# A change to a kernel

A Trainium2 kernel in raw Bass. Each change is traced through the code before it is run; then its result is given, and at the end why.

## The inputs

From the reference program:

~~~python
D_MODEL = 1024
BATCH = 1
SEQ = 1024
DEPTH = 2
DEC_BATCH = 8
DEC_SEQ = 8
PAST_LEN = 8192
PAGE_SIZE = 128
N_EVEN = (DEPTH + 1) // 2
N_ODD = DEPTH // 2
HG_HEADS = 4
HG_KDIM = 128
HG_VDIM = D_MODEL // 2 // HG_HEADS
HG_QDIM = HG_HEADS * HG_KDIM
HG_WIDTH = HG_HEADS * HG_VDIM
MLA_HEADS = 4
QK_NOPE = 128
QK_ROPE = 64
V_HEAD = 128
Q_LORA = 384
KV_LORA = 256
LAT_DIM = KV_LORA + QK_ROPE
MLA_WIDTH = MLA_HEADS * V_HEAD
MLA_SCALE = (QK_NOPE + QK_ROPE) ** -0.5
ROPE_THETA = 10000.0
Q_BLOCK = 128
NEG_BIG = -1e30
TINY = 1e-30
GLA_HEADS = 4
GLA_KEY = D_MODEL // 2
GLA_VAL = D_MODEL
GLA_HK = GLA_KEY // GLA_HEADS
GLA_HV = GLA_VAL // GLA_HEADS
GATE_RANK = 16
GATE_TAU = 16.0
D_FF = 4 * D_MODEL
CHUNK = 64
EPS = 1e-6
EVEN_SPLIT = [HG_QDIM, HG_QDIM, HG_WIDTH, HG_WIDTH, Q_LORA, KV_LORA, QK_ROPE]
EVEN_COLS = sum(EVEN_SPLIT)
ODD_SPLIT = [GLA_KEY, GLA_KEY, GLA_VAL, GLA_VAL, GATE_RANK]
ODD_COLS = sum(ODD_SPLIT)
kernel_name = 'hybrid_hgrn2_mla_gla_decode_step'
~~~

The reference program's inputs, by name, type and shape:

~~~text
x_prompt: float32 [1, 1024, 1024]
x_sample: float32 [8, 8, 1024]
cache_mla: float32 [1, 640, 128, 320]
state_hgrn: float32 [1, 8, 4, 128, 128]
state_gla: float32 [1, 8, 4, 128, 256]
page_table: int32 [8, 64]
norm_mix: float32 [2, 1024]
norm_mlp: float32 [2, 1024]
norm_final: float32 [1024]
w_in_even: float32 [1, 1024, 2752]
lower_bounds: float32 [1, 512]
hgrn_norm: float32 [1, 128]
q_norm: float32 [1, 384]
w_uq: float32 [1, 384, 768]
kv_norm: float32 [1, 256]
w_uk: float32 [1, 4, 256, 128]
w_uv: float32 [1, 4, 256, 128]
w_out_even: float32 [1, 1024, 1024]
w_in_odd: float32 [1, 1024, 3088]
w_alpha2: float32 [1, 16, 512]
b_alpha: float32 [1, 512]
gla_norm: float32 [1, 256]
w_out_odd: float32 [1, 1024, 1024]
w_up: float32 [2, 1024, 4096]
w_down: float32 [2, 4096, 1024]
~~~

## The kernel

This version passes the check below. Parts that the changes do not touch are left out, as marked.

~~~python
import math
from contextlib import ExitStack
import numpy as np
import concourse.bass as bass
from concourse import mybir
F32 = mybir.dt.float32
F32R = mybir.dt.float32r
I32 = mybir.dt.int32
ACT = mybir.ActivationFunctionType
ALU = mybir.AluOpType
AX = mybir.AxisListType
P = 128
D = 1024
KD = D // P
SEQ = 1024
NB, TS = 8, 8
NS = NB * TS
T = SEQ + NS
# ... lines 19 to 68 left out
def mm3(pe, out, w_hi, w_lo, x_hi, x_lo, first, last, onto=False):
# ... lines 70 to 78 left out
def load_stage(nc, K, following):
# ... lines 80 to 82 left out
    with Stage(nc, "load") as s:
# ... lines 84 to 101 left out
        def _(pool):
            pool.memset(K.ones[:], 1.0)
            pool.memset(K.eps[:], EPS)
            with nc.allow_non_contiguous_dma(reason="a column of each norm weight, once"):
                for n, w in enumerate([K.norm_mix[0], K.norm_mlp[0], K.norm_mix[1], K.norm_mlp[1]]):
# ... lines 107 to 123 left out
        def copy_out(eng, copy, half, copied):
            for tile in range(TILES):
                n = rows(tile)
                eng.wait_ge(turned, 2 * tile + half + 1)
                copy(K.xT[:, 4 * half:4 * half + 4, tile * P:tile * P + n], tp[2 * (tile % 2) + half][:, :, 0:n]
# ... lines 129 to 138 left out
def store_stage(nc, K):
    with Stage(nc, "store") as s:
        y, sq = s.sb("y", [P, 4, D]), s.sb("sq", [P, D])
        mean, root, rstd = s.sb("mean", [P, 9]), s.sb("root", [P, 9]), s.sb("rstd", [P, 9])
# ... lines 143 to 153 left out
        def _(pe):
            for tile in range(TILES):
                if tile >= 4:
                    pe.wait_ge(normed, tile - 3)
                for k in range(KD):
                    last = pe.transpose(tp[tile % 4][0:rows(tile), k * P:(k + 1) * P],
                                        K.xT[:, k, tile * P:tile * P + rows(tile)], K.ident[:])
                last.then_inc(turned, 1)
        @block.scalar
        def _(act):
            for tile in range(TILES):
# ... lines 165 to 168 left out
                act.activation(sq[0:n], tp[tile % 4][0:n], ACT.Square, accum_out=mean[0:n, tile:tile + 1]).then_inc(squared, 1)
                act.wait_ge(squared, tile + 1)
                act.activation(root[0:n, tile:tile + 1], mean[0:n, tile:tile + 1], ACT.Sqrt, scale=1.0 / D,
                               bias=K.eps[0:n, 0:1]).then_inc(rooted, 1)
        @block.vector
        def _(dve):
            dve.wait_ge(weight_in, 16)
            for tile in range(TILES):
                n = rows(tile)
                dve.wait_ge(rooted, tile + 1)
                dve.reciprocal(rstd[0:n, tile:tile + 1], root[0:n, tile:tile + 1]).then_inc(inverted, 1)
# ... lines 180 to 193 left out
class Norm:
    SUMS = [(0, 512), (512, 512), (1024, NS)]
    REST = KD - 1
    def __init__(self, s, K, sq, own=None):
        self.K, self.sq, self.own = K, sq, own
# ... lines 199 to 201 left out
        self.mean_in, self.logged, self.rstd_ready = s.sem("mean_in"), s.sem("logged"), s.sem("rstd_ready")
    def act_square(self, act):
        act.activation(self.sq, self.K.xT[:, self.REST, :], ACT.Square).then_inc(self.squared, 1)
    def dve_add(self, dve):
        dve.wait_ge(self.squared, 1)
        dve.tensor_tensor(self.K.acc[:], self.K.acc[:], self.sq, ALU.add).then_inc(self.added, 1)
    def pe(self, pe, parts):
# ... lines 209 to 212 left out
        for c in parts:
            t0, tn = self.SUMS[c]
            if c == 2:
                pe.wait_ge(self.logged, 1)
            out = self.psum[c % 2][:, 0:tn]
            pe.matmul(out, self.K.ones[:], self.K.acc[:, t0:t0 + tn], start=True, stop=True).then_inc(self.mean_in, 1)
    def act_rstd(self, act, before_last=None):
        for c, (t0, tn) in enumerate(self.SUMS):
# ... lines 221 to 223 left out
            act.activation(self.rstd[:, t0:t0 + tn], self.psum[c % 2][:, 0:tn], ACT.Ln,
                           scale=1.0 / D, bias=self.K.eps[:, 0:1]).then_inc(self.logged, 1)
        act.wait_ge(self.logged, len(self.SUMS))
        act.activation(self.rstd[:], self.rstd[:], ACT.Exp, scale=-0.5).then_inc(self.rstd_ready, 1)
class SquaresAhead:
    def __init__(self, s, K, sq):
        self.K, self.sq = K, sq
        self.squared, self.added = s.sem("ahead_squared"), s.sem("ahead_added")
    def square(self, act, k):
        if k >= 3:
            act.wait_ge(self.added, k - 2)
        out = self.sq[:, k % 2, :] if k else self.K.acc[:]
        act.activation(out, self.K.xT[:, k, :], ACT.Square).then_inc(self.squared, 1)
    def add(self, dve, k):
        dve.wait_ge(self.squared, k + 1)
        if k >= 2:
            dve.wait_ge(self.added, k - 1)
        dve.tensor_tensor(self.K.acc[:], self.K.acc[:], self.sq[:, k % 2, :], ALU.add).then_inc(self.added, 1)
def split_x(K, norm, x_hi, x_lo):
    def high(act, k, done):
        act.activation(x_hi[:, k, :], K.xT[:, k, :], ACT.Copy, scale=K.norms[:, norm, k:k + 1]).then_inc(done, 1)
    def low(dve, k, done):
        dve.scalar_tensor_tensor(out=x_lo[:, k, :], in0=K.xT[:, k, :], scalar=K.norms[:, norm, k:k + 1],
# ... lines 247 to 269 left out
    for c, (t0, tn) in chunks:
# ... lines 271 to 275 left out
    for c, (t0, tn) in chunks:
        pe.matmul(bank[c][:, 0:tn], w_lo[:, k, :], x_hi[:, k, t0:t0 + tn], start=False, stop=False)
    pe.wait_ge(xlo_done, k + 1)
    for c, (t0, tn) in chunks:
        yield pe.matmul(bank[c][:, 0:tn], w_hi[:, k, :], x_lo[:, k, t0:t0 + tn], start=False, stop=(k == KD - 1))
def first_two_groups(pe, bank, w, x_hi, x_lo, first, xhi_done, xlo_done, summed, norm):
    LAG = 3
    SUMS_AT, LAST_SUM_AT = (5, 7) if norm.own is None else (7, 7)
    for step in range(KD + LAG):
        if step < KD:
            for last in high_first(pe, bank[0], list(enumerate(CHUNKS)), *w(0), x_hi, x_lo, step, first, xhi_done, xlo_done):
# ... lines 287 to 291 left out
        if k >= 0:
            if k == 0:
                pe.wait_ge(first.lo_done, 2)
            for c, (t0, tn) in enumerate(CHUNKS):
# ... lines 296 to 303 left out
def mlp_stage(nc, K, name, norm, w_up, w_down, following):
# ... lines 305 to 307 left out
    at = {p: n for n, p in enumerate(PRODUCTS)}
# ... lines 309 to 315 left out
    step_up = {s: i for i, s in enumerate(UP)}
    step_down = {s: STEPS_UP + i for i, s in enumerate(DOWN)}
# ... lines 318 to 321 left out
    with Stage(nc, name) as s:
# ... lines 323 to 329 left out
        sq = ev[:, 0:4, :].rearrange("p (a b) t -> p a (b t)", a=2)
        rstd = K.acc
        X = [s.ps(f"X{i}", [P, 2, 512]) for i in range(2)]
        Y, Z = s.ps("Y", [P, 2, 512]), s.ps("Z", [P, 2, 512])
        ahead = SquaresAhead(s, K, sq)
        done = s.sem("done")
        raw_in = [s.sem(f"raw_in{i}") for i in range(4)]
# ... lines 337 to 339 left out
        last_squared, last_added, mean_in, logged, rstd_ready = (s.sem(n) for n in (
            "last_squared", "last_added", "mean_in", "logged", "rstd_ready"))
# ... lines 342 to 350 left out
        def up_blocks(m):
            u0, u1 = (raw[(2 * m + j) % 4].rearrange("p (k two n) -> p k two n", two=2, n=P) for j in range(2))
            return u0[:, :, 0, :], u0[:, :, 1, :], u1[:, :, 0, :], u1[:, :, 1, :]
# ... lines 354 to 358 left out
        def up_sums():
            return [sums[:, i, :].rearrange("p (k n) -> p k n", n=P) for i in range(2)]
        def down_sums(v):
            return [sums[:, i, (v % 2) * 2 * P:(v % 2 + 1) * 2 * P].rearrange("p (k n) -> p k n", n=P) for i in range(2)]
        def source(i):
            if i < STEPS_UP:
                g, p = UP[i]
                (a11, a12, a21, a22), (s1, s2) = up_blocks(g), up_sums()
# ... lines 367 to 370 left out
            return {1: a11, 2: a12, 6: s2, 5: s1, 7: a21, 3: s2, 4: a22}[p], {6: 4 * g + 2, 5: 4 * g + 1, 7: 4 * g + 3,
                                                                              3: 4 * g + 4}.get(p, 0)
# ... lines 373 to 378 left out
            if i < STEPS_UP:
                return i - SLOTS_UP + 1
            if i < STEPS_UP + SLOTS_DOWN:
                return STEPS_UP - SLOTS_UP + (i - STEPS_UP) // 2 + 1
            return i - SLOTS_DOWN + 1
        def two(ap):
            return ap.rearrange("p (c t) -> p c t", c=2)
        def mean_bank(c):
            return Z[:, c, :] if c < 2 else Y[:, 1, 512 - NS:512]
        def read_x(bank):
            return bank[:, :, 0:C]
        def x_part(k, half):
            return K.xT[:, k, half * HALF:(half + 1) * HALF]
        def w_norm(k):
            return K.norms[:, norm, k:k + 1]
        def a_form(b, n):
            return [f[:, n, 2 * (b % 2):2 * (b % 2) + 2, :] for f in (f_hi, f_lo, lo_plain)]
# ... lines 396 to 414 left out
        def _(sp):
            def load_up(t):
# ... lines 417 to 419 left out
                sp.dma_start(raw[i].rearrange("p (k n) -> p k n", n=P), up_v[:, :, t * P:(t + 1) * P]).then_inc(raw_in[i], 16)
            def load_down(v):
# ... lines 422 to 426 left out
                sp.dma_start(down_raw(v).rearrange("p (f n) -> p f n", n=2 * P),
                             down_v[:, 4 * b:4 * b + 4, g * 2 * P:(g + 1) * 2 * P]).then_inc(raw_in[1 + v % 3], 16)
# ... lines 429 to 481 left out
        def _(act):
            def w_high(i):
                src, sums_needed = source(i)
                if i < STEPS_UP:
                    m, p = UP[i]
                    if p == 1:
                        if m:
                            act.wait_ge(raw_in[2 * m % 4], 16 * (2 * m // 4 + (2 * m % 4 > 0)))
                    if p == 4:
                        act.wait_ge(raw_in[(2 * m + 1) % 4], 16 * ((2 * m + 1) // 4 + 1))
                else:
                    v, p = DOWN[i - STEPS_UP]
                    if p == 1:
                        act.wait_ge(raw_in[1 + v % 3], 16 * (PAIRS // 2 + v // 3 + 1))
                if sums_needed:
                    act.wait_ge(summed, sums_needed)
# ... lines 498 to 506 stand in the diff
                        act.activation(f_hi[:, n, kt, :], x_part(k, half), ACT.Copy, scale=w_norm(k)).then_inc(xhi_done, 1)
                    else:
                        act.wait_ge(taken, {5: 2 * kt + 1, 6: 2 * kt + 2, 7: 9 + kt, 4: 13 + kt}[p])
                        if p == 4:
                            act.wait_ge(xlo_pool, kt + 1)
                        src = t2_plain(kt) if p == 6 else lo_plain[:, n, kt, :]
                        act.activation(f_hi[:, n, kt, :], src, ACT.Copy).then_inc(xhi_done, 1)
# ... lines 514 to 523 stand in the diff
                act.wait_ge(done, step_up[m, p] + 1)
                if p == 1:
                    if m:
                        act.wait_ge(out["b11"], 16 * m)
                        act.wait_ge(formed, 4 * m - 3)
                    act.activation(two(b11), read_x(X[m % 2]), ACT.Copy).then_inc(copied, 1)
# ... lines 530 to 533 left out
                else:
# ... lines 535 to 537 left out
                    act.activation(two(b22), read_x(Z), ACT.Copy).then_inc(copied, 1)
            def square(m, i):
# ... lines 540 to 544 left out
                act.activation(b, b, ACT.Square).then_inc(squared, 1)
# ... lines 546 to 559 left out
                highs.setdefault(max(slot_free(i), 1), []).append(i)
            forms_at = {}
            for b in range(BLOCKS):
                for n in range(N):
                    forms_at.setdefault(a_at(b, n), []).append((b, n))
            w_high(0)
# ... lines 566 to 586 stand in the diff
                    w_high(j)
                for b, n in forms_at.get(i, []):
                    a_high(b, n)
                if following is not None and i > STEPS - GROUPS * N and (i - STEPS_UP) % N == 0:
                    g = (i - STEPS_UP) // N - (UNITS - GROUPS) - 1
                    for k in range(2 * g, min(2 * g + 2, KD - 1)):
# ... lines 593 to 598 left out
        def _(pool):
            def add(to, x, y, op, done_by):
                pool.tensor_tensor(to, x, y, op).then_inc(done_by, 1)
            def w_sums(g, blocks, temps):
                (a11, a12, a21, a22), (s1, s2) = blocks, temps
                add(s1, a21, a22, ALU.add, summed)
                pool.wait_ge(summed, 4 * g + 1)
                add(s2, s1, a11, ALU.subtract, summed)
                add(a21, a11, a21, ALU.subtract, summed)
# ... lines 608 to 613 left out
            def x_low(p):
                n = at[p]
                for kt in range(4):
                    pool.wait_ge(xhi_done, 4 * n + kt + 1)
                    src = t2_plain(kt) if p == 6 else lo_plain[:, n, kt, :]
                    add(f_lo[:, n, kt, :], src, r32(f_hi[:, n, kt, :]), ALU.subtract, xlo_pool)
# ... lines 620 to 623 left out
            def before(i):
                if i < STEPS_UP:
                    m, p = UP[i]
                    if p == 2 or (m, p) == (1, 6):
                        pool.wait_ge(raw_in[2 * m % 4], 16 * (2 * m // 4 + (2 * m % 4 > 0)))
                        pool.wait_ge(raw_in[(2 * m + 1) % 4], 16 * ((2 * m + 1) // 4 + 1))
                        w_sums(m, up_blocks(m), up_sums())
                else:
                    v, p = DOWN[i - STEPS_UP]
                    if p == 2:
                        pool.wait_ge(raw_in[1 + v % 3], 16 * (PAIRS // 2 + v // 3 + 1))
                        w_sums(PAIRS + v, down_blocks(v), down_sums(v))
            def behind(i):
                if i < STEPS_UP:
                    m, p = UP[i]
                    if p == 6:
                        last_sum(m, up_blocks(m), up_sums())
                else:
                    v, p = DOWN[i - STEPS_UP]
                    if p == 6:
                        last_sum(PAIRS + v, down_blocks(v), down_sums(v))
            lows = {}
# ... lines 646 to 657 stand in the diff
            behind(4)
            pool.wait_ge(wlo_done, 6)
            w_low(6)
            x_low(7)
            w_low(7)
# ... lines 663 to 666 left out
            for i in range(2, STEPS + 1):
                for j in lookahead.get(i, []):
# ... lines 669 to 671 left out
                for b, n in lows.get(i, []):
                    a_low(b, n)
        @block.vector
        def _(dve):
# ... lines 676 to 679 left out
            def x_low(p):
                n = at[p]
                for kt in range(4):
                    if p in FIRST_FORMS:
                        odd, half = FIRST_FORMS[p]
                        k = 2 * kt + odd
                        dve.wait_ge(xhi_done, 4 * at[p] + kt + 1)
                        dve.scalar_tensor_tensor(out=f_lo[:, n, kt, :], in0=x_part(k, half), scalar=w_norm(k),
                                                 in1=r32(f_hi[:, n, kt, :]), op0=ALU.mult, op1=ALU.subtract).then_inc(xlo_dve, 1)
                    else:
                        dve.wait_ge(xhi_done, 4 * at[p] + kt + 1)
                        dve.tensor_tensor(f_lo[:, n, kt, :], lo_plain[:, n, kt, :], r32(f_hi[:, n, kt, :]), ALU.subtract
                                          ).then_inc(xlo_dve, 1)
# ... lines 693 to 697 left out
            def c_add(m, p):
                bank, b, count, n = {2: (Y, b11, 1, 0), 7: (X[m % 2], b22, 3, 1), 3: (Z, b12, 2, 2)}[p]
                dve.wait_ge(done, step_up[m, p] + 1)
                dve.wait_ge(copied, 3 * m + count)
                dve.tensor_tensor(two(b), two(b), read_x(bank), ALU.add).then_inc(read, 1)
            def c_relu(m, p):
                b, half, n = {2: (b11, 0, 0), 7: (b22, 1, 1), 3: (b12, 1, 2)}[p]
                dve.wait_ge(read, 4 * m + n + 1)
                dve.scalar_tensor_tensor(out=b, in0=b, scalar=0.0, in1=rstd[:, half * HALF:(half + 1) * HALF],
                                         op0=ALU.max, op1=ALU.mult).then_inc(relued, 1)
# ... lines 708 to 729 left out
            def down_add(v, p):
                i = step_down[v, p]
                g = v % GROUPS
                bank, k, half = {1: (X[v % 2], 0, 0), 2: (Y, 0, 0), 6: (X[v % 2], 0, 1), 5: (Z, 1, 1), 7: (X[v % 2], 1, 1),
                                 3: (Z, 0, 1), 4: (X[v % 2], 1, 0)}[p]
# ... lines 735 to 754 left out
            x_low(1)
            w_low(1)
            x_low(2)
            w_low(2)
            t1_t2(0)
            c_add(0, 2)
# ... lines 761 to 763 left out
            dve.wait_ge(wlo_done, 5)
            w_low(5)
            x_low(5)
            dve.wait_ge(taken, 8)
            for kt in range(4):
                dve.tensor_tensor(form(7, kt), t2_plain(kt), form(7, kt), ALU.subtract).then_inc(taken, 1)
# ... lines 770 to 785 stand in the diff
                    m, p = UP[i - 1]
                    if p == 3:
                        hidden_forms(m)
                    if p == 4:
                        c21(m)
                        last_form(m)
                else:
                    down_add(*DOWN[i - 1 - STEPS_UP])
                for b, n, k in lows.get(i, []):
# ... lines 795 to 801 left out
        def _(pe):
# ... lines 803 to 812 left out
            def product(i, bank, p, kts, form):
                w = slot(i)
                for c in range(2):
                    for kt in range(kts):
                        x = [f[:, kt, c * C:(c + 1) * C] for f in form]
                        last = mm3(pe, bank[:, c, 0:C], w[0][:, kt, :], w[1][:, kt, :], x[0], x[1],
                                   p in STARTS and kt == 0, kt == kts - 1, p not in STARTS)
                last.then_inc(done, 1)
            def fresh_product(i, bank, p):
                w, n = slot(i), at[p]
                for kt in range(4):
# ... lines 824 to 828 left out
                        wait_weights(i)
                    for c in range(2):
                        pe.matmul(bank[:, c, 0:C], w[1][:, kt, :], f_hi[:, n, kt, c * C:(c + 1) * C], start=False,
                                  stop=False, skip_group_check=p not in STARTS)
                    wait_low_form(p, kt)
                    for c in range(2):
                        last = pe.matmul(bank[:, c, 0:C], w[0][:, kt, :], f_lo[:, n, kt, c * C:(c + 1) * C], start=False,
                                         stop=kt == 3, skip_group_check=p not in STARTS)
                last.then_inc(done, 1)
            def means():
                pe.wait_ge(last_added, 1)
                for c, (t0, tn) in enumerate(Norm.SUMS):
                    pe.matmul(mean_bank(c), K.ones[:], K.acc[:, t0:t0 + tn], start=True, stop=True).then_inc(mean_in, 1)
            keep_running(pe, K, Z[:, 0, :], 8)
            for i, (m, p) in enumerate(UP):
                bank = {2: Y, 5: Z, 3: Z}.get(p, X[m % 2])
                if p == 1 and m >= 2:
                    pe.wait_ge(read, 4 * m - 4)
                if p == 2 and m:
                    pe.wait_ge(read, 4 * m - 3)
                if (m, p) == (0, 5):
                    pe.wait_ge(logged, 3)
# ... lines 851 to 858 left out
                if p == 4:
                    pe.wait_ge(read, 4 * m + 2)
                if m == 0:
                    pe.wait_ge(whi_done, i + 1)
                    fresh_product(i, bank, p)
                else:
# ... lines 865 to 871 stand in the diff
                b, n = v // GROUPS, at[p]
                bank = {2: Y, 5: Z, 3: Z}.get(p, X[v % 2])
                of, q = {1: (v - 2, 4), 2: (v - 1, 2), 6: (v, 1), 5: (v - 1, 3), 7: (v, 6), 3: (v, 5), 4: (v, 7)}[p]
                if of >= 0:
                    pe.wait_ge(added, step_down[of, q] - STEPS_UP + 1)
                else:
                    pe.wait_ge(read, 4 * (PAIRS + of) + {4: 4, 2: 1, 3: 3}[q])
# ... lines 879 to 887 left out
def even_stage(nc, K, M, following):
# ... lines 889 to 892 left out
    at = {name: g for g, name in enumerate(GROUPS)}
# ... lines 894 to 899 left out
    with Stage(nc, "even") as s:
# ... lines 901 to 903 left out
        bank = [[s.ps(f"bank{i}{c}", [P, 512]) for c in range(NC)] for i in range(2)]
        sq = s.sb("sq", [P, 2, T])
        own = SquaresAhead(s, K, sq)
        norm = Norm(s, K, None, own)
# ... lines 908 to 910 left out
        sums = [K.xT[:, 6, :], K.xT[:, 7, :]]
        high, low = split_x(K, 0, x_hi, x_lo)
        raw_in = [s.sem("raw_in0"), s.sem("raw_in1")]
# ... lines 914 to 928 left out
        def _(sp):
            def load(g):
                i = g % 2
                if g == at["kr", 0]:
                    for to in (0, ROPE):
                        sp.dma_start(raw[i][:, :, to:to + ROPE], wv[:, :, Z_KR:Z_KR + ROPE]).then_inc(raw_in[i], 8 * 2)
                else:
                    sp.dma_start(raw[i], wv[:, :, column(g):column(g) + P]).then_inc(raw_in[i], 16)
# ... lines 937 to 943 left out
            sp.dma_start(K.x_save, K.xT[:]).then_inc(saved, 16)
# ... lines 945 to 964 left out
        def _(act):
# ... lines 966 to 968 left out
            def split_later(g):
                i = g % 2
                twice = 16 if i == at["kr", 0] % 2 and g >= at["kr", 0] else 0
                act.wait_ge(raw_in[i], 16 * (g // 2 + i) + twice)
                act.wait_ge(summed, 3 * g - 3)
                split(g)
            def squares(n, name):
                slot, count, _, _ = LATENTS[name]
                for k in range(count):
# ... lines 978 to 982 left out
                    out = sq[:, k % 2, :] if k else sums[n]
                    act.activation(out, K.xT[:, slot + k, :], ACT.Square).then_inc(lat_squared, 1)
            def root(n, name):
                _, _, size, _ = LATENTS[name]
                for c, (t0, tn) in enumerate(Norm.SUMS):
                    act.wait_ge(lat_mean, 3 * n + c + 1)
                    act.activation(sums[n][:, t0:t0 + tn], norm.psum[c % 2][:, 0:tn], ACT.Ln, scale=1.0 / size,
                                   bias=K.eps[:, 0:1]).then_inc(lat_logged, 1)
                act.wait_ge(lat_logged, 3 * n + 3)
                act.activation(sums[n], sums[n], ACT.Exp, scale=-0.5).then_inc(lat_rstd, 1)
            first.high(act, 0)
            for k in range(KD):
                if k == 2:
                    first.high(act, 1)
                if k == 3:
                    act.wait_ge(raw_in[1], 16)
# ... lines 999 to 1004 left out
            for g in range(2, N):
# ... lines 1006 to 1009 left out
                if g == FORM_Q + 1:
                    root(0, "q")
                if g == SUM_KV + 1:
                    squares(1, "kv")
                if g == FORM_KV + 1:
                    root(1, "kv")
        @block.vector
        def _(dve):
# ... lines 1018 to 1029 left out
            def evacuate(g, c):
                t0, tn = CHUNKS[c]
                if g in LATENT:
                    if c == 0 and g == LATENT[0]:
                        dve.wait_ge(saved, 16)
                    dst = K.xT[:, g - LATENT[0], t0:t0 + tn]
# ... lines 1036 to 1042 left out
            def add_squares(n, name):
                _, count, _, _ = LATENTS[name]
                for k in range(1, count):
# ... lines 1046 to 1048 left out
                    dve.tensor_tensor(sums[n], sums[n], sq[:, k % 2, :], ALU.add).then_inc(lat_added, 1)
            def normalise(n, name):
# ... lines 1051 to 1053 left out
                for k in range(count):
                    dve.scalar_tensor_tensor(out=K.xT[:, slot + k, :], in0=K.xT[:, slot + k, :], scalar=weight[:, k:k + 1],
# ... lines 1056 to 1081 left out
        def _(pe):
# ... lines 1083 to 1085 left out
            def group(g):
                i = g % 2
                pe.wait_ge(lo_done, g + 1)
                for c, (t0, tn) in enumerate(CHUNKS):
# ... lines 1090 to 1094 left out
            def mean(n, name):
                pe.wait_ge(lat_added, (2, 3)[n])
                if n == 0:
                    pe.wait_ge(norm.logged, len(Norm.SUMS))
                for c, (t0, tn) in enumerate(Norm.SUMS):
# ... lines 1100 to 1112 left out
def latent_stage(nc, K, M):
# ... lines 1114 to 1127 left out
    at = {name: n for n, (name, _) in enumerate(USES)}
# ... lines 1129 to 1133 left out
    with Stage(nc, "latent") as s:
        cq = K.xT[:, 0:3, :]
# ... lines 1136 to 1139 left out
        by_sin, by_cos = (K.xT[:, i, 0:2 * 512].rearrange("p (n t) -> p n t", n=2) for i in (6, 7))
# ... lines 1141 to 1146 left out
        hq, logf, hk, sig = (K.xT[:, i, :] for i in (M.HQ, M.LOGF, M.HK, M.SIG))
# ... lines 1148 to 1173 left out
        def _(pe):
# ... lines 1175 to 1178 left out
            def rotate(m):
                if m < 2:
                    wait_read(pe, ("q", 4 + m, NC - 1))
                for c, (t0, tn) in enumerate(CHUNKS):
                    pe.matmul(bank(("rot", m, c))[:, 0:tn], M.rot[:], x_rot[m][:, t0:t0 + tn], start=True, stop=True
                              ).then_inc(filled, 1)
            def queries(g):
                for c, (t0, tn) in enumerate(CHUNKS):
# ... lines 1187 to 1332 left out
def prompt_attention_stage(nc, K, M):
# ... lines 1334 to 1341 left out
    with Stage(nc, "pattn") as s:
# ... lines 1343 to 1347 left out
        S = [s.ps(f"S{i}", [P, SEQ]) for i in range(2)]
# ... lines 1349 to 1362 left out
        def _(sp):
            sp.dma_start(pages[:], K.page_table.broadcast_to([P, NB * PAGES])).then_inc(table_in, 16)
            sp.dma_start(unit[:], K.c_unit).then_inc(table_in, 16)
            sp.dma_start(K.xT[:, 7, :], K.c_starts).then_inc(starts_in, 16)
# ... lines 1367 to 1373 left out
        def _(pool):
            parts = M.index.shape[1] * P // pages.shape[1] // 8
            pool.wait_ge(table_in, 32)
            for n in range(parts):
                of = slice(32 * n, 32 * n + 32)
                pool.tensor_scalar(M.index[of, :], pages[of, n::parts], 32.0, unit[of, 0:1], ALU.mult, ALU.add
                                   ).then_inc(index_made, 1)
            pool.wait_ge(index_made, parts)
# ... lines 1382 to 1384 left out
            hq = K.xT[:, M.HQ, :]
            pool.tensor_tensor(hq, hq, K.xT[:, M.SIG, :], ALU.mult).then_inc(q_silu, 1)
# ... lines 1387 to 1391 left out
        def _(dve):
# ... lines 1393 to 1415 left out
            def running_sum():
                logf = K.xT[:, M.LOGF, :]
# ... lines 1418 to 1420 left out
                dve.tensor_tensor_scan(K.xT[:, M.HB, :], K.xT[:, 7, :], logf, 0.0, ALU.mult, ALU.add)
# ... lines 1422 to 1464 left out
        def _(pe):
            def score(n):
# ... lines 1467 to 1476 left out
                for c, (k0, kn) in enumerate(chunks):
# ... lines 1478 to 1515 left out
def even_mix_stage(nc, K, M):
# ... lines 1517 to 1561 left out
    at = {name: n for n, (name, _) in enumerate(USES)}
# ... lines 1563 to 1570 left out
    with Stage(nc, "mix") as s:
# ... lines 1572 to 1581 left out
        hq, logf, hk, hb, soft, q_dec = (K.xT[:, i, :] for i in (M.HQ, M.LOGF, M.HK, M.HB, 4, 5))
        x = [K.xT[:, 6, :], K.xT[:, 7, :]]
        gate_sig, ho = x
        dec = s.sb("dec", [P, 2, T])
        sq, rstd = dec[:, 0, :], dec[:, 1, :]
# ... lines 1587 to 1595 left out
        S, O, HB = s.ps("S", [P, 512]), s.ps("O", [P, 512]), s.ps("HB", [P, C, P])
# ... lines 1597 to 1612 left out
        q_silu, q_ready, logged, clamped, b_made, k_diff, expb_out, k_decay = (s.sem(n) for n in (
            "q_silu", "q_ready", "logged", "clamped", "b_made", "k_diff", "expb_out", "k_decay"))
# ... lines 1615 to 1645 left out
        def _(sp):
# ... lines 1647 to 1686 left out
            for h in range(HEADS - 1):
                sp.dma_start(K.xT[:, h, :], K.mix[row(0, h), :]).then_inc(row_back, 16)
            for h, free in enumerate((None, None, (h_valued, 2 * HEADS), (gate_made, HEADS))):
                if free is not None:
                    sp.wait_ge(*free)
                sp.dma_start(K.xT[:, 3 + h, 0:SEQ], K.mix[row(4 * P, h), 0:SEQ]).then_inc(row_back, 16)
# ... lines 1693 to 1759 left out
        def _(pe):
# ... lines 1761 to 1776 left out
            def score(step):
# ... lines 1778 to 1782 left out
                for f, part_of in enumerate(FORMS):
# ... lines 1784 to 1862 left out
            def head_end(h):
# ... lines 1864 to 1870 left out
                for c, (t0, tn) in enumerate(CHUNKS):
                    b = bank(("m", h, c))
                    pe.matmul(b[:, 0:tn], K.ones[:], sq[:, t0:t0 + tn], start=True, stop=True).then_inc(turned, 1)
# ... lines 1874 to 1923 left out
        def _(act):
# ... lines 1925 to 1964 left out
            def log_gate(h):
                act.wait_ge(f_clamped, h)
                act.activation(logf, logf, ACT.Ln).then_inc(logged, 1)
# ... lines 1968 to 1998 left out
            def head_out(h):
# ... lines 2000 to 2002 left out
                act.activation(sq[:, 0:SEQ], HB[:].rearrange("p c t -> p (c t)"), ACT.Square)
                act.wait_ge(h_valued, 2 * h + 2)
                act.activation(ho[:, SEQ:T], o_sample, ACT.Copy)
                act.activation(sq[:, SEQ:T], o_sample, ACT.Square).then_inc(h_o_out, 1)
            def mean_logs(h):
                for c, (t0, tn) in enumerate(CHUNKS):
# ... lines 2009 to 2011 left out
            def root(h):
                act.wait_ge(*emptied(("m", h, NC - 1)))
                act.activation(rstd, rstd, ACT.Exp, scale=-0.5).then_inc(rstd_out, 1)
            def slot(n):
# ... lines 2016 to 2033 left out
                for h in range(HEADS):
# ... lines 2035 to 2037 left out
                    if own_slot == 18:
                        root(h)
# ... lines 2040 to 2081 left out
        def _(dve):
# ... lines 2083 to 2118 left out
            def running_sum(h, between):
                dve.wait_ge(logged, h)
# ... lines 2121 to 2290 left out
def odd_stage(nc, K, G, following):
# ... lines 2292 to 2297 left out
    at = {name: g for g, name in enumerate(GROUPS)}
# ... lines 2299 to 2324 left out
    with Stage(nc, "odd") as s:
# ... lines 2326 to 2328 left out
        bank = [[s.ps(f"bank{i}{c}", [P, 512]) for c in range(NC)] for i in range(2)]
        zout, norm = s.sb("zout", [P, ZB, T]), Norm(s, K, G.f[:, 0, :])
# ... lines 2331 to 2337 left out
        raw_in = [s.sem("raw_in0"), s.sem("raw_in1")]
# ... lines 2339 to 2366 left out
        def _(sp):
            def load(g):
                i = g % 2
                sp.dma_start(raw[i][:, :, 0:cols(g)], wv[:, :, column(g):column(g) + cols(g)]).then_inc(raw_in[i], 16)
# ... lines 2371 to 2392 left out
            sp.dma_start(K.x_save, K.xT[:]).then_inc(scan_in, 16)
# ... lines 2394 to 2413 left out
        def _(act):
# ... lines 2415 to 2417 left out
            def split_later(g):
                act.wait_ge(raw_in[g % 2], 16 * (g // 2 + g % 2))
                act.wait_ge(summed, 3 * g - 3)
                split(g)
            def add_bias():
                act.wait_ge(gate_in, 32)
                for h in range(HEADS):
                    for c, (t0, tn) in enumerate(CHUNKS):
# ... lines 2426 to 2441 left out
            for k in range(KD):
                if k == 2:
                    first.high(act, 1)
                if k == 3:
                    act.wait_ge(raw_in[1], 16)
# ... lines 2447 to 2568 left out
        def _(pe):
# ... lines 2570 to 2572 left out
            def group(g):
                i, w = g % 2, cols(g)
                pe.wait_ge(lo_done, g + 1)
                for c, (t0, tn) in enumerate(CHUNKS):
# ... lines 2577 to 2581 left out
            def gate_logits():
                pe.wait_ge(gate_in, 32)
                pe.wait_ge(norm.logged, len(norm.SUMS))
                pe.wait_ge(evacuated, 3 * GATE + 9)
                for h in range(HEADS):
                    for c, (t0, tn) in enumerate(CHUNKS):
# ... lines 2588 to 2598 left out
def gla_stage(nc, K, G):
# ... lines 2600 to 2638 left out
    at = {name: n for n, (name, _) in enumerate(USES)}
# ... lines 2640 to 2644 left out
    with Stage(nc, "gla") as s:
# ... lines 2646 to 2648 left out
        early_o, early_sq, rstd = s.sb("o", [P, 2, VC, T]), s.sb("sq", [P, VC, T]), G.rstd
# ... lines 2650 to 2751 left out
        def _(pool):
# ... lines 2753 to 2767 left out
            def sum_squares(h):
                pool.wait_ge(o_read, 5 * h + 5)
                wait_read(pool, ("o", h, 3))
                sq = sq_of(h)
                pool.tensor_tensor(sq[:, 0, :], sq[:, 0, :], sq[:, 1, :], ALU.add).then_inc(o_summed, 1)
# ... lines 2773 to 2793 left out
        def _(pe):
# ... lines 2795 to 2875 left out
            def means(h):
                pe.wait_ge(o_summed, h + 1)
                for c, (t0, tn) in enumerate(CHUNKS):
                    pe.matmul(bank(("m", h, c))[:, 0:tn], K.ones[:], early_sq[:, 0, t0:t0 + tn], start=True, stop=True
                              ).then_inc(filled, 1)
            for p in range(HEADS + 1):
                for i in range(SLOTS):
# ... lines 2883 to 2894 left out
                    if 0 < p < HEADS and i == 6:
                        means(p - 1)
# ... lines 2897 to 2900 left out
        def _(act):
            def value_out(h, part):
# ... lines 2903 to 2910 left out
                act.activation(sq_of(h)[:, vc, t], b[:], ACT.Square).then_inc(read_act, 1)
            def sample_out(h):
# ... lines 2913 to 2917 left out
                act.activation(sq_of(h)[:, :, SEQ:T], b, ACT.Square).then_inc(read_act, 1)
# ... lines 2919 to 2946 left out
            def roots(h):
                if h:
                    act.wait_ge(normed, VC * h)
                for c, (t0, tn) in enumerate(CHUNKS):
# ... lines 2951 to 2970 left out
        def _(dve):
# ... lines 2972 to 3033 left out
            def apply_gate(h):
                dve.wait_ge(gate_made, h + 1)
                for c in range(VC):
                    dve.wait_ge(normed, VC * h + c + 1)
                    dve.tensor_tensor(K.xT[:, VC * h + c, :], o_of(h)[:, c, :], gate_of(h)[:, c, :], ALU.mult).then_inc(final, 1)
            def sum_last_squares():
                sq = G.last_sq
                wait_read(dve, ("o", HEADS - 1, 2))
                for t in (slice(0, 512), slice(SEQ, T)):
                    dve.tensor_tensor(sq[:, 0, t], sq[:, 0, t], sq[:, 1, t], ALU.add)
# ... lines 3044 to 3056 left out
def even_out_stage(nc, K, M, following):
# ... lines 3058 to 3063 left out
    with Stage(nc, "evenout") as s:
# ... lines 3065 to 3067 left out
        last = s.sb("last", [NB, 2, P + Q])
# ... lines 3069 to 3072 left out
        ahead = SquaresAhead(s, K, s.sb("sq", [P, 2, T]))
        bank = [[s.ps(f"bank{i}{c}", [P, 512]) for c in range(NC)] for i in range(2)]
        A, B = s.ps("A", [P, 512]), s.ps("B", [P, 512])
        raw_in = [s.sem("raw_in0"), s.sem("raw_in1")]
# ... lines 3077 to 3091 left out
        def _(sp):
            def load(g):
                sp.dma_start(raw[g % 2], wv[:, :, g * P:(g + 1) * P]).then_inc(raw_in[g % 2], 16)
            def back(k):
                sp.wait_ge(xlo_done, k + 1)
                sp.dma_start(K.xT[:, SLOT[k], :], K.x_save[:, SLOT[k], :]).then_inc(x_back, 16)
# ... lines 3098 to 3118 left out
        def _(act):
            def high(k):
                act.activation(x_hi[:, k, columns(k)], K.xT[:, SLOT[k], columns(k)], ACT.Copy).then_inc(xhi_done, 1)
            def split(g):
                act.wait_ge(raw_in[g % 2], 16 * (g // 2 + g % 2))
# ... lines 3124 to 3155 left out
        def _(dve):
            def low(k):
                dve.wait_ge(xhi_done, k + 1)
                t = columns(k)
                dve.tensor_tensor(x_lo[:, k, t], K.xT[:, SLOT[k], t], r32(x_hi[:, k, t]), ALU.subtract).then_inc(xlo_done, 1)
# ... lines 3161 to 3202 left out
            for g, c in ORDER + [(g, c) for g in range(2, N) for c in range(NC)]:
                t0, tn = CHUNKS[c]
                dve.wait_ge(summed, count(g, c))
                dve.tensor_tensor(K.xT[:, g, t0:t0 + tn], K.xT[:, g, t0:t0 + tn], bank[g % 2][c][:, 0:tn], ALU.add
# ... lines 3207 to 3210 left out
        def _(pe):
# ... lines 3212 to 3217 left out
            def early(g, k):
                chunks = list(enumerate(CHUNKS))[0:NC if k < HEADS else NC - 1]
# ... lines 3220 to 3247 left out
            for r, to in enumerate((A, B)):
# ... lines 3249 to 3258 left out
            for c, to in enumerate((A, B)):
# ... lines 3260 to 3286 left out
def odd_out_stage(nc, K, G, following):
    N, VC, LAST = KD, 2, 6
    V = VC * P
    with Stage(nc, "oddout") as s:
# ... lines 3291 to 3293 left out
        bank = [[s.ps(f"bank{i}{c}", [P, 512]) for c in range(NC)] for i in range(2)]
        mean = [s.ps("mean0", [P, 512]), s.ps("mean1", [P, 512])]
        ahead = SquaresAhead(s, K, s.sb("sq", [P, 2, T]))
        raw_in = [s.sem("raw_in0"), s.sem("raw_in1")]
# ... lines 3298 to 3300 left out
        o_summed, mean_made, logged, rstd_out, normed, final = (s.sem(n) for n in (
            "o_summed", "mean_made", "logged", "rstd_out", "normed", "final"))
# ... lines 3303 to 3307 left out
        def _(sp):
            def load(g):
                sp.dma_start(raw[g % 2], wv[:, :, g * P:(g + 1) * P]).then_inc(raw_in[g % 2], 16)
            def back(k):
                sp.wait_ge(xlo_done, k + 1)
                sp.dma_start(K.xT[:, k, :], K.x_save[:, k, :]).then_inc(x_back, 16)
# ... lines 3314 to 3334 left out
        def _(act):
            def high(k):
                if k >= LAST:
                    act.wait_ge(final, k - LAST + 1)
                act.activation(x_hi[:, k, :], K.xT[:, k, :], ACT.Copy).then_inc(xhi_done, 1)
            def split(g):
                act.wait_ge(raw_in[g % 2], 16 * (g // 2 + g % 2))
# ... lines 3342 to 3350 left out
            for c, (t0, tn) in enumerate(Norm.SUMS):
# ... lines 3352 to 3354 left out
                act.activation(G.rstd[:, t0:t0 + tn], mean[c % 2][:, 0:tn], ACT.Ln, scale=1.0 / V, bias=K.eps[:, 0:1]
                               ).then_inc(logged, 1)
            high(4)
            act.wait_ge(logged, NC)
# ... lines 3359 to 3367 left out
        def _(dve):
            def low(k):
                dve.wait_ge(xhi_done, k + 1)
                dve.tensor_tensor(x_lo[:, k, :], K.xT[:, k, :], r32(x_hi[:, k, :]), ALU.subtract).then_inc(xlo_done, 1)
# ... lines 3372 to 3374 left out
            def gate(c):
                dve.wait_ge(normed, c + 1)
                dve.tensor_tensor(K.xT[:, LAST + c, :], o[:, c, :], G.last_gate[:, c, :], ALU.mult).then_inc(final, 1)
            rest, sq = slice(512, SEQ), G.last_sq
            dve.tensor_tensor(sq[:, 0, rest], sq[:, 0, rest], sq[:, 1, rest], ALU.add).then_inc(o_summed, 1)
# ... lines 3380 to 3394 left out
            for g in range(N):
                for c, (t0, tn) in enumerate(CHUNKS):
                    dve.wait_ge(summed, 3 * g + c + 1)
                    dve.tensor_tensor(K.xT[:, g, t0:t0 + tn], K.xT[:, g, t0:t0 + tn], bank[g % 2][c][:, 0:tn], ALU.add
# ... lines 3399 to 3402 left out
        def _(pe):
            def means(parts):
                pe.wait_ge(o_summed, 1)
                for c in parts:
                    t0, tn = Norm.SUMS[c]
                    if c == 2:
                        pe.wait_ge(logged, 1)
                    pe.matmul(mean[c % 2][:, 0:tn], K.ones[:], G.last_sq[:, 0, t0:t0 + tn], start=True, stop=True
                              ).then_inc(mean_made, 1)
            keep_running(pe, K, mean[0], 8)
            LAG, MEANS_AT = 2, 1
            for step in range(KD + LAG):
                if step < KD:
                    for end in high_first(pe, bank[0], list(enumerate(CHUNKS)), w_hi[:, 0], w_lo[:, 0], x_hi, x_lo, step, first,
# ... lines 3417 to 3419 left out
                if step == MEANS_AT + 1:
                    means((2,))
                k = step - LAG
                if k >= 0:
                    if k == 0:
                        pe.wait_ge(lo_done, 2)
                    for c, (t0, tn) in enumerate(CHUNKS):
# ... lines 3427 to 3430 left out
                if step == MEANS_AT:
                    means((0, 1))
            for g in range(2, N):
                pe.wait_ge(lo_done, g + 1)
                for c, (t0, tn) in enumerate(CHUNKS):
# ... lines 3436 to 3440 left out
            pe.wait_ge(logged, NC)
            keep_running(pe, K, mean[0], 4)
def first_mixers(nc, K, between, following):
    with ExitStack() as stack:
# ... lines 3445 to 3454 left out
        with ExitStack() as prompt:
# ... lines 3456 to 3459 left out
            M.ckv, M.kpe = K.xT[:, 3:5, :], K.xT[:, 5, :]
# ... lines 3461 to 3471 left out
def second_mixer(nc, K, between, following):
    with ExitStack() as stack:
        G = Kit()
# ... lines 3475 to 3486 left out
def program(nc, K):
    with ExitStack() as stack:
        def keep(name, shape, dt=F32):
            return stack.enter_context(nc.sbuf_tensor(name, shape, dt))
        K.xT = keep("xT", [P, KD, T])
        K.ident, K.ones = keep("ident", [P, P]), keep("ones", [P, P])
        K.norms, K.eps = keep("norms", [P, 4, KD]), keep("eps", [P, 1])
        K.first, K.acc = keep("first", [P, KD * P]), keep("acc", [P, T])
# ... lines 3495 to 3532 left out
    K = Kit()
    K.x_prompt, K.x_sample = a["x_prompt"][0], a["x_sample"].rearrange("b t d -> (b t) d")
    K.cache, K.page_table = a["cache_mla"][0], a["page_table"].rearrange("(a b) p -> a (b p)", a=1)
    K.state_hgrn, K.state_gla = a["state_hgrn"], a["state_gla"]
    K.norm_mix, K.norm_mlp, K.norm_final = a["norm_mix"], a["norm_mlp"], a["norm_final"]
    K.w_in_even, K.w_out_even, K.w_in_odd, K.w_out_odd = a["w_in_even"], a["w_out_even"], a["w_in_odd"], a["w_out_odd"]
    K.w_up, K.w_down, K.w_uq, K.w_uk, K.w_uv = a["w_up"], a["w_down"], a["w_uq"], a["w_uk"], a["w_uv"]
    K.q_norm, K.kv_norm, K.hgrn_norm, K.gla_norm = a["q_norm"], a["kv_norm"], a["hgrn_norm"], a["gla_norm"]
    K.lower_bounds, K.w_alpha2, K.b_alpha = a["lower_bounds"], a["w_alpha2"], a["b_alpha"]
    K.c_ident, K.c_cos, K.c_sin, K.c_rot, K.c_causal = a["c_ident"], a["c_cos"], a["c_sin"], a["c_rot"], a["c_causal"]
    K.c_newmask, K.c_levels, K.c_starts, K.c_own = a["c_newmask"], a["c_levels"], a["c_starts"], a["c_own"]
    K.c_unit = a["c_unit"]
    K.z = nc.dram_tensor("projections", [Z_ROWS, T], F32, kind="Internal").ap()
    K.mix = nc.dram_tensor("mixed", [D, T], F32, kind="Internal").ap()
    K.forms = nc.dram_tensor("forms", [HEADS, len(LEVELS) + 2, P, T], F32, kind="Internal").ap()
    K.hidden = nc.dram_tensor("hidden", [len(PRODUCTS), FF // (2 * P), P, T // 2], F32, kind="Internal").ap()
    K.x_save = nc.dram_tensor("residual", [P, KD, T], F32, kind="Internal").ap()
    K.y_prompt, K.y_sample = o["y_prompt"][0], o["y_sample"].rearrange("b t d -> (b t) d")
    K.rows_prompt = o["mla_rows_prompt"][0, 0]
    K.rows_sample = o["mla_rows_sample"][0].rearrange("b t c -> (b t) c")
    K.hgrn_prompt, K.hgrn_sample = o["hgrn_state_prompt"][0, 0], o["hgrn_state_sample"][0]
    K.gla_prompt, K.gla_sample = o["gla_state_prompt"][0, 0], o["gla_state_sample"][0]
# ... lines 3555 to 3566 left out
~~~

## The check

Each version is built for the chip and then run in the instruction-level simulator with its race detector on. The run must end, and the outputs must be finite and agree with the reference within bounds. A version can fail by a data race, a semaphore race, a deadlock, NaN or inf, wrong values, a read of memory that it has not written, or a refusal by the build. The simulator fills memory that was never written with NaN and refuses most reads of bytes that still belong to an earlier tile. The race detector takes semaphore waits and drains, with what follows from them, as order. Queue order serves between TensorE's matmuls and transposes, except in the row-tile case below; on another engine it does not order a compute instruction's write after an earlier compute instruction's read, whatever the distance. It also counts as data races, when nothing orders them, two engines on one PSUM bank and 32-partition quadrant, reads included; two matmuls from different row tiles of one tiling mode into one bank and quadrant; and two Pool instructions in which different Q7 cores both read or both write the same 16 partitions, the cores being counted from each operand's start partition. A wait on an engine's compute instruction covers its earlier compute instructions. Most reads of SBUF or PSUM bytes last written under another tensor's name are refused, padding included.

## Change 1, to the kernel above

~~~diff
--- before.py
+++ after.py
@@ -498,9 +498,9 @@
                 if slot_free(i) > 0:
                     act.wait_ge(done, slot_free(i))
                 act.activation(slot(i)[0], src, ACT.Copy).then_inc(whi_done, 1)
-            def x_high(p):
+            def x_high(p, kts=range(4)):
                 n = at[p]
-                for kt in range(4):
+                for kt in kts:
                     if p in FIRST_FORMS:
                         odd, half = FIRST_FORMS[p]
                         k = 2 * kt + odd
@@ -514,10 +514,11 @@
             def scale_b11():
                 for kt in range(4):
                     act.activation(lo_plain[:, at[7], kt, :], x_part(2 * kt, 0), ACT.Copy, scale=w_norm(2 * kt)).then_inc(scaled, 1)
-            def root():
+            def log_means():
                 for c, (t0, tn) in enumerate(Norm.SUMS):
                     act.wait_ge(mean_in, c + 1)
                     act.activation(rstd[:, t0:t0 + tn], mean_bank(c), ACT.Ln, scale=1.0 / D, bias=K.eps[:, 0:1]).then_inc(logged, 1)
+            def root():
                 act.wait_ge(logged, len(Norm.SUMS))
                 act.activation(rstd[:], rstd[:], ACT.Exp, scale=-0.5).then_inc(rstd_ready, 1)
             def copy(m, p):
@@ -566,21 +567,24 @@
             x_high(1)
             w_high(1)
             x_high(2)
+            act.activation(sq[:, 1, :], K.xT[:, KD - 1, :], ACT.Square).then_inc(last_squared, 1)
             copy(0, 1)
             w_high(2)
             scale_b11()
             w_high(3)
             w_high(4)
             w_high(5)
-            x_high(6)
+            x_high(6, range(1))
+            log_means()
+            x_high(6, range(1, 2))
+            root()
+            x_high(6, range(2, 4))
             x_high(5)
             for i in range(2, STEPS + 1):
                 if i in copies:
                     copy(*copies[i])
                 for m, j in squares.get(i, []):
                     square(m, j)
-                if i == 4:
-                    root()
                 for p in {5: (7,), 6: (3, 4)}.get(i, ()):
                     x_high(p)
                 for j in highs.get(i, []):
@@ -646,12 +650,10 @@
             for b in range(BLOCKS):
                 for n in ON_POOL:
                     lows.setdefault(a_at(b, n) + 1, []).append((b, n))
-            last = K.xT[:, KD - 1, :]
-            add(sq[:, 1, :], last, last, ALU.mult, last_squared)
+            pool.wait_ge(raw_in[1], 16)
+            w_sums(0, up_blocks(0), up_sums())
             pool.wait_ge(last_squared, 1)
             add(K.acc[:], K.acc[:], sq[:, 1, :], ALU.add, last_added)
-            pool.wait_ge(raw_in[1], 16)
-            w_sums(0, up_blocks(0), up_sums())
             pool.wait_ge(wlo_done, 4)
             w_low(4)
             x_low(6)
@@ -770,16 +772,18 @@
             for kt in range(4):
                 less(form(4, kt), 2 * kt + 1, 0, t2_plain(kt))
             x_low(3)
-            x_low(4)
             dve.wait_ge(rstd_ready, 1)
             c_relu(0, 2)
+            c_add(0, 7)
+            x_low(4)
+            c_relu(0, 7)
             adds = {}
             for m in range(PAIRS):
                 for p in (2, 7, 3):
                     adds.setdefault(add_at[m, p], []).append((m, p))
             for i in range(5, STEPS + 1):
-                if (0, 2) not in adds.get(i, []):
-                    for m, p in adds.get(i, []):
+                for m, p in adds.get(i, []):
+                    if (m, p) not in ((0, 2), (0, 7)):
                         c_add(m, p)
                         c_relu(m, p)
                 if i <= STEPS_UP:
@@ -865,7 +869,7 @@
                     wait_weights(i)
                     n = at[p]
                     product(i, bank, p, 4, (f_hi[:, n], f_lo[:, n]))
-                if (m, p) == (1, 2):
+                if (m, p) == (0, 2):
                     means()
             for v, p in DOWN:
                 i = step_down[v, p]
~~~

### Trace

Step 1. Diff in order.
- `x_high(p, kts)`: loop range becomes a parameter; touches f_hi, `xhi_done`, `taken`.
- `root()` is split: `log_means()` reads `mean_bank(c)` (PSUM Z banks 0 and 1, and Y bank 1 columns 448:512), writes rstd (K.acc) and raises `logged`; `root()` does the Exp and raises `rstd_ready`.
- ACT body: the square of xT slot 7 moves from Pool to ACT (`sq[:, 1, :]`, `last_squared`); `x_high(6)` is cut in three around `log_means()` and `root()`; the root at i == 4 goes.
- Pool: `w_sums(0, ...)` now precedes the add into K.acc (`last_added`).
- DVE: `c_add(0, 7)` and `c_relu(0, 7)` move ahead of the loop, around `x_low(4)`, and are skipped inside it.
- PE: `means()` runs after (0, 2) instead of (1, 2).

Step 2. In what order does UP run? The UP definition is left out, but printed lines constrain it. PE has `if (m, p) == (0, 5): pe.wait_ge(logged, 3)`, and in the passing code `logged` depends on means after (1, 2). So (1, 2) precedes (0, 5), or that kernel would hang. Pool's `behind(4)` does `last_sum` only for p == 6, and w_sums has a special case at (1, 6). This fits (0,1), (0,2), (1,1), (1,2), (0,6), (0,5), (0,7), with steps 0 to 6. What follows needs that (1,2) lies between (0,2) and (0,5).

Step 3. The new square on ACT: `act.activation(sq[:, 1, :], K.xT[:, KD - 1, :], ACT.Square)` raises `last_squared` to 1, and Pool waits for 1 before reading it. Operands are SBUF fp32, which is legal. The producer-to-reader edge is closed by `pool.wait_ge(last_squared, 1)`. sq aliases `ev[:, 0:4, :]`; where b11 sits in ev is left out, so whether `copy(0, 1)` can overwrite it is not decided here.

Step 4. Can the chain to means hang? Pool waits `raw_in[1]` 16, does the sums with `summed`, then adds into acc. PE waits `last_added` 1 after (0, 2). ACT has by then issued w_high 0 to 5, one x_high(6) tile (waiting `taken` 2), then `log_means` waiting mean_in 1, 2, 3. Nothing printed on the Pool path waits for `logged`. PE's (0, 2) needs forms 1 and 2 and early weights, all issued ahead of `log_means`. No cycle appears.

Step 5. Z under the earlier means. Bank 0 of Z receives `keep_running` output before, queue-ordered on PE. The first product to use Z is (0, 5), after `logged` 3. ACT's reads of chunks 0 and 1 are therefore finished first. Z closes.

Step 6. Does anybody use Y bank 1 while means writes it? `mean_bank(2)` returns `Y[:, 1, 512 - NS:512]`, columns 448:512 of Y's second 2 KiB bank. Product (0, 2) writes `bank[:, c, 0:C]` with bank = Y, so c = 1 lies in the same bank. Its evacuation is DVE's `c_add(0, 2)`: `dve.wait_ge(done, step_up[0, 2] + 1)`, that is done >= 2, and copied >= 1, then `dve.tensor_tensor(two(b), two(b), read_x(bank), ALU.add).then_inc(read, 1)`. `read_x(Y)` is `Y[:, :, 0:C]`, both banks, all 128 partitions.

In the new version PE ends (0, 2), raising done to 2, and enters `means()`. Its only wait is `pe.wait_ge(last_added, 1)`. Matmuls for c = 0 and 1 go to Z, then c = 2 goes to Y bank 1.

Is there an edge from `c_add(0, 2)` to that matmul? `last_added` comes from Pool, after `raw_in[1]`, `summed` and `last_squared`. `last_squared` comes from ACT before `copy(0, 1)`, while `c_add(0, 2)` needs that copy. Neither carries `read`. The unprinted tail of w_sums could hold a wait, but one on `read` is neither shown nor assumed.

Is there an edge from the matmul to `c_add`? DVE's `rstd_ready` wait comes later, after x_low(3), so none. PE write and DVE read of one bank and quadrant are unordered. The disjoint columns do not help: the Trainium skill's PSUM page says different columns of one bank and quadrant still collide.

Step 7. Was the old place guarded? There (1, 2) first waits `read` 4*1-3 = 1, so `c_add(0, 2)` had completed before (1, 2) and hence before means. `c_add(1, 2)` sits in the DVE loop behind `dve.wait_ge(rstd_ready, 1)`, which follows all three Ln reads. The old location had both edges; the move removes the first.

Step 8. The other side of Y: product (1, 2) now follows means. Its printed wait is `read` >= 1, besides weights. ACT's Ln for c = 2 reads Y bank 1 after x_high(6, range(1)), and w_high(3), which (1, 2) needs, is issued before `log_means`. No printed edge puts that Ln before (1, 2)'s writes to Y bank 1. Lines 851 to 858 are left out and might hold a wait, so this second conflict is only likely. They stand before the product in the loop body, so they cannot order `c_add(0, 2)` before the means that follow (0, 2): that read itself waits for (0, 2) to finish.

Step 9. Accumulation bits: start=True in Y bank 1 clears bits after (0, 2) has ended with stop at kt == 3, so no open group of Y is harmed. Values would be intact apart from the collision.

Step 10. acc under `log_means`: chunk 0 of rstd is written after mean_in 1, while PE may still read acc[:, 512:1024]; the column ranges are disjoint. Exp over all of it follows `logged` 3, with every mean matmul finished. This closes.

Step 11. DVE's moved `c_add(0, 7)` waits done 7 and copied 3, before x_low(4). PE reaches (0, 7) without form 4, whose product comes later; (0, 4) waits `read` 2, supplied by `c_add(0, 2)` and `c_add(0, 7)`. c_relu waits `read` 2, matching n = 1. The `read` order (2, 7, 3) is kept. The schedule of the copies is partly unprinted, but nothing printed forms a cycle.

Step 12. Weighing. The first fault met is the unordered pair in Y bank 1: means' third matmul on PE against `c_add(0, 2)` on DVE, unordered by any printed line. The pair of step 8 supports it. A deadlock is not indicated. The forecast is a data race through a PSUM bank conflict.

Verdict before the run: it fails with a data race (chance of passing: 6 in 100).

### Result

The version failed with a data race.

~~~text
PsumBankConflict: PSUM bank conflict (core 0): DVE READ(mlp0_Y) and the earlier PE WRITE(mlp0_Y) both use PSUM bank 5, partitions 0-31, and nothing orders them: the earlier instruction is PE instruction #6207 and engine DVE is only synchronized with PE instructions through #6204.
Prior Instruction I-16680 :  PE Matmult out=[dt.float32@mlp0_Y_set+960:[[1024, 128], [1, 64]]] in=[dt.float32@acc_set+1024:[[1088, 128], [1, 64]], dt.float32@ones_set:[[128, 128], [1, 128]]] start_tensor_calc=True stop_tensor_calc=True tile_size=(128, 128) tile_position=(0, 0)  update:S[mlp0_mean_in]++1
Current Instruction I-15258 : DVE TensorTensor wait:S[mlp0_copied]>=1 out=[dt.float32@mlp0_ev_set:[[3264, 128], [1, 544]]] in=[dt.float32@mlp0_ev_set:[[3264, 128], [1, 544]], dt.float32@mlp0_Y_set:[[1024, 128], [512, 2], [1, 272]]] op=AluOpType.add  update:S[mlp0_read]++1
~~~

## Trying a fix

Step 6 found this fault. PE #6207 is the c = 2 mean: +960 is 512 + 448 in `mlp0_Y`, bank 5 here. DVE I-15258 is `c_add(0, 2)`, synchronized through #6204 only. The same c = 2 placement causes step 8's likely conflict, so that mean moves behind (1, 2).

~~~diff
--- before.py
+++ after.py
@@ -840,7 +840,8 @@
                                          stop=kt == 3, skip_group_check=p not in STARTS)
                 last.then_inc(done, 1)
-            def means():
+            def means(parts):
                 pe.wait_ge(last_added, 1)
-                for c, (t0, tn) in enumerate(Norm.SUMS):
+                for c in parts:
+                    t0, tn = Norm.SUMS[c]
                     pe.matmul(mean_bank(c), K.ones[:], K.acc[:, t0:t0 + tn], start=True, stop=True).then_inc(mean_in, 1)
             keep_running(pe, K, Z[:, 0, :], 8)
@@ -871,5 +872,7 @@
                     product(i, bank, p, 4, (f_hi[:, n], f_lo[:, n]))
                 if (m, p) == (0, 2):
-                    means()
+                    means((0, 1))
+                if (m, p) == (1, 2):
+                    means((2,))
             for v, p in DOWN:
                 i = step_down[v, p]
~~~

Product (1, 2) waits `read` 1, so the third mean follows `c_add(0, 2)`; `c_add(1, 2)` waits for `rstd_ready`, behind all Ln reads. The first two means stay early in Z, and `mean_in` still reaches 3. New risk: ACT holds the rest of `x_high(6)` until (1, 2) ends, a deadlock only if left-out DVE lines make `w_low(3)` need it. Aliasing of `sq` by `ev` could hide a second race. Passing is more likely than not. Chance of passing: 73 in 100.

The patched version passed the check.

The run confirms that the Y pair is ordered and that holding the rest of `x_high(6)` behind (1, 2) deadlocks nothing; the patched version was not run on a chip. The patch cures the fault. It gives up part of the change: the third mean, and with it the Exp, waits for (1, 2) again. Waits for `read` 1 before that mean and `logged` 3 before (1, 2) would order both pairs too, but that was not tried. Since `log_means` stands behind `w_high(5)` on ACT, it could deadlock if the left-out `slot_free` makes `w_high(5)` wait for (1, 2).

## Why change 1 failed

The deciding rule, one PSUM bank and quadrant for one engine at a time, is in the message and on the Trainium skill's PSUM page. That page measured TensorE writes against VectorE reads at disjoint columns: an error and mostly wrong read data. On a chip the result would be at risk if the two overlap in time; this kernel was not run on one. Before the change, `pe.wait_ge(read, 4 * m - 3)` ahead of (1, 2) protected the read.

The trace in hindsight. The forecast before the first run was right, and step 6 decided it. Step 7 correctly named the lost protection.

Steps 2, 5, 8 and 11 used an inferred UP order, which the code left out; the patched version's placement fits it but does not print it. Step 3's open doubt is settled by the message: the ev row is 3264 = 6 * 544 elements and b11 starts at 0, while `sq[:, 1, :]` covers elements 1088 to 2175, so `copy(0, 1)` does not overwrite it.

Step 8's second conflict, ACT's Ln of Y bank 1 against (1, 2), stays likely: no run names it. The patched version lacks it, since the mean that this Ln reads is written after (1, 2).

To carry over. When a small PSUM result parked in spare columns of a busy bank is moved earlier, look for waits, or what follows from them, that order its write after every other engine's last read or write of that bank and quadrant. Each read of it must likewise be ordered before another engine's next access there. Disjoint columns do not separate them.
